# SSD mixer: z projection of the looped groups done as 512-wide matmuls, its two halves copied by ScalarE and added by VectorE, with the gate Silu and the squares scratch moved to suit

A Trainium2 kernel in raw Bass, reviewed for correctness before it was run.

## The reference

~~~python
import math
import jax, jax.numpy as jnp
from jax import lax
import numpy as np
D_MODEL = 1024
BATCH = 1
SEQ = 256
DEPTH = 2
N_MIXERS = 2
D_FF = 2816
NORM_EPS = 1e-6
N_NORMS = 6
MACARON_WEIGHT = 0.5
GLA_HEADS = 4
GLA_DK = D_MODEL // 2
GLA_DV = D_MODEL
GLA_HK = GLA_DK // GLA_HEADS
GLA_HV = GLA_DV // GLA_HEADS
GLA_RANK = 16
GLA_GATE_NORMALIZER = 16.0
GLA_CHUNK = 64
GLA_IN = 2 * GLA_DK + 2 * GLA_DV + GLA_RANK
SSD_EXPAND = 2
SSD_DI = SSD_EXPAND * D_MODEL
SSD_HEADDIM = 64
SSD_HEADS = SSD_DI // SSD_HEADDIM
SSD_STATE = 128
SSD_GROUPS = 8
SSD_HPG = SSD_HEADS // SSD_GROUPS
SSD_CONV = 4
SSD_CHUNK = 64
SSD_CONV_DIM = SSD_DI + 2 * SSD_GROUPS * SSD_STATE
SSD_IN = SSD_DI + SSD_CONV_DIM + SSD_HEADS
kernel_name = 'hybrid_gla_ssd_macaron_sandwich'
def rmsnorm(x, g):
    xf = x.astype(jnp.float32)
    y = xf * lax.rsqrt(jnp.mean(xf * xf, axis=-1, keepdims=True) + NORM_EPS)
    return (y * g.astype(jnp.float32)).astype(x.dtype)
def swiglu(h, w_gate, w_up, w_down):
    return (jax.nn.silu(h @ w_gate) * (h @ w_up)) @ w_down
def gla_mixer(h, w_in, w_gk2, b_gk, g_norm, w_out):
    f32 = jnp.float32
    bsz, t_len, _ = h.shape
    n = t_len // GLA_CHUNK
    proj = h @ w_in
    q, k, v, r, lr = jnp.split(proj, [GLA_DK, 2 * GLA_DK, 2 * GLA_DK + GLA_DV, 2 * GLA_DK + 2 * GLA_DV], axis=-1)
    gk = jax.nn.log_sigmoid((lr @ w_gk2 + b_gk).astype(f32)) / GLA_GATE_NORMALIZER
    qc = q.astype(f32).reshape(bsz, n, GLA_CHUNK, GLA_HEADS, GLA_HK) * (GLA_HK ** -0.5)
    kc = k.astype(f32).reshape(bsz, n, GLA_CHUNK, GLA_HEADS, GLA_HK)
    vc = v.astype(f32).reshape(bsz, n, GLA_CHUNK, GLA_HEADS, GLA_HV)
    gc = gk.reshape(bsz, n, GLA_CHUNK, GLA_HEADS, GLA_HK)
    b = jnp.cumsum(gc, axis=2)
    b_mid = b[:, :, GLA_CHUNK // 2:GLA_CHUNK // 2 + 1]
    q_in = qc * jnp.exp(b - b_mid)
    k_in = kc * jnp.exp(b_mid - b)
    causal = jnp.tril(jnp.ones((GLA_CHUNK, GLA_CHUNK), dtype=bool))
    scores = jnp.einsum('bcihd,bcjhd->bchij', q_in, k_in)
    scores = jnp.where(causal, scores, 0.0)
    o_intra = jnp.einsum('bchij,bcjhv->bcihv', scores, vc)
    b_last = b[:, :, -1]
    q_inter = qc * jnp.exp(b)
    k_state = kc * jnp.exp(b_last[:, :, None] - b)
    def step(state, xs):
        q_i, k_i, v_i, dec = xs
        o_i = jnp.einsum('bihd,bhdv->bihv', q_i, state)
        state = state * jnp.exp(dec)[..., None] + jnp.einsum('bjhd,bjhv->bhdv', k_i, v_i)
        return state, o_i
    s0 = jnp.zeros((bsz, GLA_HEADS, GLA_HK, GLA_HV), f32)
    xs = (jnp.moveaxis(q_inter, 1, 0), jnp.moveaxis(k_state, 1, 0), jnp.moveaxis(vc, 1, 0), jnp.moveaxis(b_last, 1, 0))
    _, o_inter = lax.scan(step, s0, xs)
    o = (o_intra + jnp.moveaxis(o_inter, 0, 1)).reshape(bsz, t_len, GLA_HEADS, GLA_HV)
    o = rmsnorm(o, g_norm.reshape(GLA_HEADS, GLA_HV)).reshape(bsz, t_len, GLA_DV)
    o = o.astype(h.dtype) * jax.nn.silu(r)
    return o @ w_out
def ssd_mixer(h, w_in, conv_w, conv_b, dt_bias, a_log, d_skip, g_norm, w_out):
    f32 = jnp.float32
    bsz, t_len, _ = h.shape
    n = t_len // SSD_CHUNK
    proj = h @ w_in
    z, xbc, dt = jnp.split(proj, [SSD_DI, SSD_DI + SSD_CONV_DIM], axis=-1)
    xbc = lax.conv_general_dilated(xbc, conv_w[:, None, :].astype(xbc.dtype), window_strides=(1,),
                                   padding=[(SSD_CONV - 1, 0)], dimension_numbers=('NWC', 'WIO', 'NWC'),
                                   feature_group_count=SSD_CONV_DIM)
    xbc = jax.nn.silu(xbc + conv_b)
    xs_, bm, cm = jnp.split(xbc, [SSD_DI, SSD_DI + SSD_GROUPS * SSD_STATE], axis=-1)
    dt = jax.nn.softplus(dt.astype(f32) + dt_bias.astype(f32))
    a = -jnp.exp(a_log.astype(f32)).reshape(SSD_GROUPS, SSD_HPG)
    x_c = xs_.astype(f32).reshape(bsz, n, SSD_CHUNK, SSD_GROUPS, SSD_HPG, SSD_HEADDIM)
    b_c = bm.astype(f32).reshape(bsz, n, SSD_CHUNK, SSD_GROUPS, SSD_STATE)
    c_c = cm.astype(f32).reshape(bsz, n, SSD_CHUNK, SSD_GROUPS, SSD_STATE)
    dt_c = dt.reshape(bsz, n, SSD_CHUNK, SSD_GROUPS, SSD_HPG)
    cs = jnp.cumsum(dt_c * a, axis=2)
    causal = jnp.tril(jnp.ones((SSD_CHUNK, SSD_CHUNK), dtype=bool))[:, :, None, None]
    seg = cs[:, :, :, None] - cs[:, :, None, :]
    decay = jnp.exp(jnp.where(causal, seg, -jnp.inf))
    cb = jnp.einsum('bcigs,bcjgs->bcijg', c_c, b_c)
    wmat = cb[..., None] * decay * dt_c[:, :, None]
    y_diag = jnp.einsum('bcijgh,bcjghp->bcighp', wmat, x_c)
    cs_last = cs[:, :, -1]
    w_state = jnp.exp(cs_last[:, :, None] - cs) * dt_c
    c_dec = jnp.exp(cs)
    def step(state, xs):
        c_i, cd_i, b_i, w_i, x_i, dl = xs
        y_i = jnp.einsum('blgs,bghps,blgh->blghp', c_i, state, cd_i)
        state = state * jnp.exp(dl)[..., None, None] + jnp.einsum('blgs,blgh,blghp->bghps', b_i, w_i, x_i)
        return state, y_i
    s0 = jnp.zeros((bsz, SSD_GROUPS, SSD_HPG, SSD_HEADDIM, SSD_STATE), f32)
    xs = (jnp.moveaxis(c_c, 1, 0), jnp.moveaxis(c_dec, 1, 0), jnp.moveaxis(b_c, 1, 0),
          jnp.moveaxis(w_state, 1, 0), jnp.moveaxis(x_c, 1, 0), jnp.moveaxis(cs_last, 1, 0))
    _, y_off = lax.scan(step, s0, xs)
    y = y_diag + jnp.moveaxis(y_off, 0, 1) + d_skip.astype(f32).reshape(SSD_GROUPS, SSD_HPG)[..., None] * x_c
    y = y.reshape(bsz, t_len, SSD_DI)
    y = y * jax.nn.silu(z.astype(f32))
    y = rmsnorm(y.reshape(bsz, t_len, SSD_GROUPS, SSD_DI // SSD_GROUPS),
                g_norm.reshape(SSD_GROUPS, SSD_DI // SSD_GROUPS)).reshape(bsz, t_len, SSD_DI)
    return y.astype(h.dtype) @ w_out
def setup_inputs(seed: int = 0) -> dict:
    key = jax.random.key(seed)
    ks = jax.random.split(key, 20)
    f32 = jnp.float32
    n_gla = (DEPTH + 1) // 2
    n_ssd = DEPTH // 2
    def nrm(k, shape, scale):
        return jax.random.normal(k, shape, f32) * scale
    x = nrm(ks[0], (BATCH, SEQ, D_MODEL), 1.0)
    ffn_w_gate = nrm(ks[1], (DEPTH, 2, D_MODEL, D_FF), D_MODEL ** -0.5)
    ffn_w_up = nrm(ks[2], (DEPTH, 2, D_MODEL, D_FF), D_MODEL ** -0.5)
    ffn_w_down = nrm(ks[3], (DEPTH, 2, D_FF, D_MODEL), D_FF ** -0.5)
    norm_gain = 1.0 + nrm(ks[4], (DEPTH, N_NORMS, D_MODEL), 0.05)
    gla_w_in = nrm(ks[5], (n_gla, D_MODEL, GLA_IN), D_MODEL ** -0.5)
    gla_w_gk2 = nrm(ks[6], (n_gla, GLA_RANK, GLA_DK), GLA_RANK ** -0.5)
    gla_b_gk = nrm(ks[7], (n_gla, GLA_DK), 0.1)
    gla_norm = 1.0 + nrm(ks[8], (n_gla, GLA_DV), 0.05)
    gla_w_out = nrm(ks[9], (n_gla, GLA_DV, D_MODEL), GLA_DV ** -0.5)
    ssd_w_in = nrm(ks[10], (n_ssd, D_MODEL, SSD_IN), D_MODEL ** -0.5)
    ssd_conv_w = nrm(ks[11], (n_ssd, SSD_CONV, SSD_CONV_DIM), SSD_CONV ** -0.5)
    ssd_conv_b = nrm(ks[12], (n_ssd, SSD_CONV_DIM), 0.05)
    dt0 = jnp.exp(jax.random.uniform(ks[13], (n_ssd, SSD_HEADS), f32, math.log(1e-3), math.log(0.1)))
    ssd_dt_bias = dt0 + jnp.log(-jnp.expm1(-dt0))
    ssd_A_log = jnp.log(jax.random.uniform(ks[14], (n_ssd, SSD_HEADS), f32, 1.0, 16.0))
    ssd_D = 1.0 + nrm(ks[15], (n_ssd, SSD_HEADS), 0.1)
    ssd_norm = 1.0 + nrm(ks[16], (n_ssd, SSD_DI), 0.05)
    ssd_w_out = nrm(ks[17], (n_ssd, SSD_DI, D_MODEL), SSD_DI ** -0.5)
    return {'x': x, 'ffn_w_gate': ffn_w_gate, 'ffn_w_up': ffn_w_up, 'ffn_w_down': ffn_w_down,
            'norm_gain': norm_gain, 'gla_w_in': gla_w_in, 'gla_w_gk2': gla_w_gk2, 'gla_b_gk': gla_b_gk,
            'gla_norm': gla_norm, 'gla_w_out': gla_w_out, 'ssd_w_in': ssd_w_in, 'ssd_conv_w': ssd_conv_w,
            'ssd_conv_b': ssd_conv_b, 'ssd_dt_bias': ssd_dt_bias, 'ssd_A_log': ssd_A_log, 'ssd_D': ssd_D,
            'ssd_norm': ssd_norm, 'ssd_w_out': ssd_w_out}
def reference(x, ffn_w_gate, ffn_w_up, ffn_w_down, norm_gain, gla_w_in, gla_w_gk2, gla_b_gk, gla_norm,
              gla_w_out, ssd_w_in, ssd_conv_w, ssd_conv_b, ssd_dt_bias, ssd_A_log, ssd_D, ssd_norm, ssd_w_out):
    for i in range(DEPTH):
        g = norm_gain[i]
        h = swiglu(rmsnorm(x, g[0]), ffn_w_gate[i, 0], ffn_w_up[i, 0], ffn_w_down[i, 0])
        x = x + MACARON_WEIGHT * rmsnorm(h, g[1])
        h = rmsnorm(x, g[2])
        j = i // N_MIXERS
        if i % N_MIXERS == 0:
            h = gla_mixer(h, gla_w_in[j], gla_w_gk2[j], gla_b_gk[j], gla_norm[j], gla_w_out[j])
        else:
            h = ssd_mixer(h, ssd_w_in[j], ssd_conv_w[j], ssd_conv_b[j], ssd_dt_bias[j], ssd_A_log[j],
                          ssd_D[j], ssd_norm[j], ssd_w_out[j])
        x = x + rmsnorm(h, g[3])
        h = swiglu(rmsnorm(x, g[4]), ffn_w_gate[i, 1], ffn_w_up[i, 1], ffn_w_down[i, 1])
        x = x + MACARON_WEIGHT * rmsnorm(h, g[5])
    return x
_drawn_inputs = setup_inputs
def setup_inputs(seed=0):
    import zlib
    import numpy as np
    out = dict(_drawn_inputs(seed))
    spreads = {}
    factors = {}
    for name, (base, spread) in spreads.items():
        noise = np.random.default_rng([zlib.crc32(name.encode()), seed]).standard_normal(out[name].shape)
        drawn = base * np.exp(spread * noise) if base else spread * noise
        out[name] = __import__('jax').numpy.asarray(drawn.astype(out[name].dtype))
    for name, factor in factors.items():
        out[name] = (out[name] * factor).astype(out[name].dtype)
    return out
~~~

## The kernel before

This version passed the check below.

Parts that the change does not touch are left out, as marked.

~~~python
import itertools
from contextlib import ExitStack
import concourse.bass as bass
from concourse import mybir
ALU = mybir.AluOpType
ACT = mybir.ActivationFunctionType
F32 = mybir.dt.float32
F32R = mybir.dt.float32r
P = 128
T = 256
NT = T // P
D = 1024
KD = D // P
D_FF = 2816
UW = 256
UNIT = KD * UW
NF = D_FF // UW
EPS = 1e-6
CH = 64
HPG = 4
HD = 64
GLA_H = 4
GLA_RANK = 16
SSD_G = 8
SSD_H = 32
DI = 2048
CONV = 4
NEVER = -1.0e30
SLOT_P1, SLOT_P2, SLOT_P3, SLOT_O = 0, 1, 2, 3
SLOT_DOWN = 2, 3
NQ = 4
QW = UNIT // NQ
CONST_IDENT, CONST_EPS, CONST_ALL = 2, 6, 13
SSD_WEIGHTS = 4
SSD_STEPS = 2
MASKED_FIRST, SPREAD_FIRST = 2, 4
GROUP_COLS = HPG * T
PHASES = [("ffn", 0, 0), ("gla", 0, 0), ("ffn", 0, 1), ("ffn", 1, 0), ("ssd", 0, 0), ("ffn", 1, 1)]
NPH = len(PHASES)
PAIRED = ("gla", "ssd")
# ... lines 41 to 104 left out
def trunk(nc, x, ffn_w_gate, ffn_w_up, ffn_w_down, norm_gain, gla_w_in, gla_w_gk2, gla_b_gk,
          gla_norm, gla_w_out, ssd_w_in, ssd_conv_w, ssd_conv_b, ssd_dt_bias, ssd_A_log, ssd_D,
          ssd_norm, ssd_w_out, out):
    with ExitStack() as ctx:
        def sb(name, shape, dt=F32):
            return ctx.enter_context(nc.sbuf_tensor(name, shape, dt))
        def sem(name):
            return ctx.enter_context(nc.semaphore(name))
# ... lines 113 to 127 left out
        wm = sb("wm", [P, NT, HPG, P])
        zf = sb("zf", [P, NT, 256])
        zs = sb("zs", [P, NT, 256])
        vs = sb("vs", [P, NT, 256])
        yn = sb("yn", [P, NT, 256])
        dtw = sb("dtw", [P, KD, SSD_H])
        sw = sb("sw", [P, KD, 2, SSD_H], F32R)
        ident = sb("ident", [P, P])
        tri = sb("tri", [P, P])
        ones = sb("ones", [P, P])
        zr = sb("zr", [P, P], F32R)
        pcol = sb("pcol", [P, 2, P])
        r_wide = vs[:, 0, :]
        sums, low_sums = fm, ca
        xtok = scr[:, 0, 0:512].rearrange("p (t n) -> p t n", t=NT)
        st = scr[:, 0, 512:1280].rearrange("p (c n) -> p c n", c=3)
        bcb = scr[:, 0, 1280:1664]
        halves = [scr[:, 1, o:o + 512] for o in (512, 1536)]
        zn = scr[:, 1, D:D + 512].rearrange("p (t n) -> p t n", t=NT)
        prow = zs[:, 0, 0:2 * P].rearrange("p (a n) -> p a n", a=2)
        lrw = exps[:, 0:KD * GLA_RANK].rearrange("p (k n) -> p k n", k=KD)
        wgk = xdt[0:GLA_RANK, :, :].rearrange("p t n -> p (t n)")
        lrT = dx[0:GLA_RANK, 0, :]
        dtT = xw[0:SSD_H, 0, :]
        csT = dx[0:SSD_H, 0, :]
        cs_rows = nc.dram_tensor("cs_rows", (SSD_H, T), F32, kind="Internal").ap()
        hb = sb("hb", [P, 3, SSD_H])
        dtv = sb("dtv", [P, 8, NT, SSD_H])
        edl = sb("edl", [P, 4, SSD_H])
        sm = sb("sm", [P, 48])
        minus_half = sb("minus_half", [P, NT])
        spare = sb("spare", [P, 1])
        ps = ctx.enter_context(nc.psum_tensor("ps", [P, 8, 512], F32))
        grow = zf[0:12 * KD, 0, 0:P]
        JUNK = scr[:, 1, 0:D]
        NORMED = scr[:, 0, :].rearrange("p (t d) -> p t d", t=NT)
        EPS_COL = {1.0: sm[:, 30:31], 0.5: sm[:, 31:32], 1.0 / 16: sm[:, 28:29]}
        DUMMY = sm[:, 29:30]
        SS = [[sm[:, 2 * t + n:2 * t + n + 1] for n in range(2)] for t in range(NT)]
# ... lines 167 to 170 left out
        GAINED = scr[:, 1, D:2 * D], scr[:, 0, D:2 * D]
        DT, DA, CS, CSL, WST, CDEC, TA, TB = range(8)
        NEG = DA
        A, B, C, E = 4, 5, 6, 7
# ... lines 175 to 200 left out
        r_row, lr_scaled, r_squared = sem("r_row"), sem("lr_scaled"), sem("r_squared")
        small_hi, small_lo, small_mm, small_out, dt_T = (sem(n) for n in (
            "small_hi", "small_lo", "small_mm", "small_out", "dt_T"))
        gla_mm, gla_dve, gla_act = sem("gla_mm"), sem("gla_dve"), sem("gla_act")
        ssd_mm, ssd_dve, ssd_act = sem("ssd_mm"), sem("ssd_dve"), sem("ssd_act")
        cs_copied, cs_stored, cs_causal, decay_done = (sem(n) for n in ("cs_copied", "cs_stored", "cs_causal", "decay_done"))
        cs_loaded = [sem(f"cs_loaded{g}") for g in range(SSD_G)]
        p1_out, p2_out, p3_out = sem("p1_out"), sem("p2_out"), sem("p3_out")
        conv_step, feat_done = sem("conv_step"), sem("feat_done")
        tok_T, tok_out, tok_mul = sem("tok_T"), sem("tok_out"), sem("tok_mul")
        e_mm, e_out, w_done = sem("e_mm"), sem("e_out"), sem("w_done")
        upd_mm, state_done = sem("upd_mm"), sem("state_done")
        in_mm, off_mm = sem("in_mm"), sem("off_mm")
        y_done, y_sq, y_out, yn_done = sem("y_done"), sem("y_sq"), sem("y_out"), sem("yn_done")
        zs_done, zn_out = sem("zs_done"), sem("zn_out")
        yT_mm, yT_hi, yT_lo = sem("yT_mm"), sem("yT_hi"), sem("yT_lo")
        root_y = sem("root_y")
        gate_half = sem("gate_half")
        joined, skipped = sem("joined"), sem("skipped")
        root_step, root_pool = sem("root_step"), sem("root_pool")
        def gain_row(j):
            return norm_gain.rearrange("l n d -> (l n) d")[j:j + 1, :].broadcast_to([P, D])
        block = ctx.enter_context(nc.Block())
        @block.sync
        def _(sp):
            def at(value):
                return value if isinstance(value, int) else sp.snap(value)
            def cols(w, col, n=UW):
                return w.rearrange("(k p) n -> p k n", p=P)[:, :, bass.ds(col, n)]
            def load_cols(slot, w, col, count):
                dst = raw[:, slot, :].rearrange("p (k n) -> p k n", k=KD)
                src = cols(w, at(col))
                if count is not None:
                    sp.wait_ge(lo_done[slot], count)
                for h in (1, 0):
                    ks = slice(h * KD // 2, (h + 1) * KD // 2)
                    sp.dma_start(dst[:, ks, :], src[:, ks, :]).then_inc(loaded[slot], 16)
            def load_two(slot, w, col0, col1, count):
                dst = raw[:, slot, :].rearrange("p (k c n) -> p k c n", k=KD, c=2)
                starts = at(col0), at(col1)
                if count is not None:
                    sp.wait_ge(lo_done[slot], count)
                for c, col in enumerate(starts):
                    sp.dma_start(dst[:, :, c, :], cols(w, col, P)).then_inc(loaded[slot], 16)
            def load_rows(slot, w, row, count):
                dst = raw[:, slot, :].rearrange("p (j n) -> p j n", j=2)
                starts = at(row), at(row + P)
                if count is not None:
                    sp.wait_ge(lo_done[slot], count)
                for j in (1, 0):
                    sp.dma_start(dst[:, j, :], w[bass.ds(starts[j], P), :]).then_inc(loaded[slot], 16)
            def quarter(w, slot, q):
                dst = raw[:, slot, :].rearrange("p (k n) -> p k n", k=KD)
                ks = slice(2 * q, 2 * q + 2)
                sp.dma_start(dst[:, ks, :], cols(w, 0)[:, ks, :]).then_inc(first_in[q], 16)
            def load_gate_up(wg, colg, wu, colu, unit, h):
                ks = slice(h * KD // 2, (h + 1) * KD // 2)
                sp.wait_ge(gu_lo, unit * 4 + (2 * h - 2))
                for slot, w, col in ((0, wg, at(colg)), (1, wu, at(colu))):
                    dst = raw[:, slot, :].rearrange("p (k n) -> p k n", k=KD)
                    sp.dma_start(dst[:, ks, :], cols(w, col)[:, ks, :]).then_inc(gu_loaded[h], 16)
            def load_first(ph, slot):
                if ph == NPH:
                    return
                kind, layer, which = PHASES[ph]
                if kind == "ffn":
                    wg, wu = ffn_w_gate[layer, which], ffn_w_up[layer, which]
                    for s in range(2):
                        if used_before(ph, s):
                            sp.wait_ge(lo_done[s], used_before(ph, s))
                    load_gate_up(wg, 0, wu, 0, gate_units_before(ph), slot)
                    return
# ... lines 273 to 363 left out
        def _(pool):
# ... lines 365 to 406 left out
            def side_products(g):
                G = groups_before("ssd")
# ... lines 409 to 431 left out
            def norm_root(kind, g):
                G = groups_before(kind)
# ... lines 434 to 489 left out
        def _(act):
# ... lines 491 to 704 left out
            def gla_start(ph, n0):
                unit = gate_units_before(ph)
                def pair_out(t):
                    act.wait_ge(gu_mm, unit * 2 + t + 1)
                    act.wait_ge(r_done, NT * ph + t + 1)
                    act.activation(zf[:, t, :], ps[:, t, 0:UW], ACT.Copy, scale=RPRE[t]).then_inc(p2_out, 1)
                    act.wait_ge(r_squared, 1)
                    act.activation(vs[:, t, :], ps[:, t, UW:2 * UW], ACT.Copy, scale=R2[:, t:t + 1]).then_inc(p3_out, 1)
                hi(SLOT_P3, n0[SLOT_P3])
                pair_out(0)
# ... lines 715 to 745 left out
            def ssd_start(ph, n0):
                unit = gate_units_before(ph)
                def pair_out(t):
                    act.wait_ge(gu_mm, unit * 2 + t + 1)
                    act.activation(zf[:, t, :], ps[:, t, 0:UW], ACT.Copy).then_inc(p3_out, 1)
                    act.activation(zn[:, t, :], ps[:, t, UW:2 * UW], ACT.Copy).then_inc(zn_out, 1)
                def feature_out(slot, count, c, out, done):
                    act.wait_ge(tile_mm[slot], count * 2 + c + 1)
                    act.activation(out, ps[:, A + c, 0:T], ACT.Copy).then_inc(done, 1)
                act.wait_ge(small_mm, 2)
# ... lines 756 to 781 left out
            def mixer(ph, kind, n):
                G = groups_before(kind)
# ... lines 784 to 786 left out
                def body(g, proj, scan, outp):
# ... lines 788 to 792 left out
                    tail = scan and not proj
                    def gate_silu():
                        if not first:
                            if ssd:
                                act.wait_ge(y_done, g - 1)
                            else:
                                act.wait_ge(y_out, 2 * (g - 1 + G))
                        act.wait_ge(p3_out if ssd else p2_out, 2 * (g - 1 + G) + 2)
                        act.activation(zs[:, :, :], zf[:, :, :], ACT.Silu).then_inc(zs_done, 1)
                    def feature(o, c):
                        act.wait_ge(conv_step, 16 * o + (16 if c > 1 else 8))
                        tile = 2 * o + c if c < 2 else o + 8 * c
                        act.activation(fm[:, c, :], ca[:, c, :], ACT.Silu,
                                       bias=pcol[:, 1, bass.ds(tile, 1)]).then_inc(feat_done, 1)
                    def squares(by_tile=False):
                        for t in range(NT):
                            if by_tile and t == 1:
                                act.wait_ge(y_done, g + 1)
                            act.activation(JUNK[:, t * 256:(t + 1) * 256], yn[:, t, :] if ssd else ps[:, A + t, 0:256],
                                           ACT.Square, accum_out=sm[:, 8 + t:9 + t]).then_inc(y_sq, 1)
                    def p3_tile(o, t, bank):
                        act.wait_ge(tile_mm[SLOT_P3], (o + n0[SLOT_P3]) * 2 + t + 1)
                        act.activation((zf if ssd else vs)[:, t, :], ps[:, bank, 0:T], ACT.Copy,
                                       scale=1.0 if ssd else R2[:, t:t + 1]).then_inc(p3_out, 1)
                    def y_root():
                        act.wait_ge(y_sq, 2 * (g - 1 + G) + 2)
                        for t in range(NT):
                            act.activation(sm[:, 26 + t:27 + t], sm[:, 8 + t:9 + t], ACT.Sqrt, scale=1.0 if ssd else R2[:, t:t + 1],
                                           bias=EPS_COL[1.0 / 16]).then_inc(root_y, 1)
                    second = ssd and isinstance(g, int) and g == 2
                    if scan and not tail and not (ssd and first) and not second:
                        gate_silu()
                    if proj:
                        if not ssd:
                            act.wait_ge(feat_done, 4 * (g + G))
                        if scan and ssd and not first and not second:
                            halves_out(SLOT_P1, g + n0[SLOT_P1], A, p1_out, 4 * (g - 2) - 2)
                        else:
                            tiles_out(SLOT_P1, g + n0[SLOT_P1], A,
                                      [feat[:, c, CONV - 1:] if ssd else ca[:, c, :] for c in range(2)], p1_out)
                    def transposed(bank):
                        act.wait_ge(yT_mm, g - 2 + G + 1)
                        par = 0 if scan else 1
                        for j in range(2):
                            act.activation(hT[:, par, j, 0, :], ps[:, bank if scan or j == 0 else B, j * T:(j + 1) * T], ACT.Copy,
                                           scale=pcol[:, 1, bass.ds(2 * g + (gain0 - 4 + j), 1)]).then_inc(yT_hi, 1)
                    if outp and (proj or not scan) and not second:
                        transposed(C)
                    def rows_out():
                        act.wait_ge(tok_T, g - 1 + G + 1)
                        act.wait_ge(tok_mul, 2 * (g - 1))
                        act.wait_ge(skipped, g - 1)
                        act.activation(xtok[:, :, :].rearrange("p t n -> p (t n)"), ps[:, E, :], ACT.Copy).then_inc(tok_out, 1)
                    if scan and not second and not (tail and ssd):
                        act.wait_ge(tok_T, g - 1 + G + 1)
# ... lines 848 to 888 left out
                    if scan and ssd:
                        act.wait_ge(e_mm, g - 1 + G + 1)
                        act.activation(bcb[:, :], ps[:, B if tail else C, 0:384], ACT.Copy).then_inc(e_out, 1)
                    if first and ssd:
                        hi(SLOT_P1, g + n0[SLOT_P1] + 1)
                        gate_silu()
                        act.wait_ge(zs_done, G + 1)
                        act.activation(zf[:, :, :], zn[:, :, :], ACT.Copy).then_inc(p3_out, 2)
                        decays(g)
                        tiles_out(SLOT_P2, g + n0[SLOT_P2], 0, [feat[:, 2 + c, CONV - 1:] for c in range(2)], p2_out)
# ... lines 899 to 904 left out
                    if ahead and not ssd:
                        act.wait_ge(p2_out, 2 * (g + G) + 2)
                        act.activation(xtok, zf[:, :, :], ACT.Silu).then_inc(zs_done, 1)
                        act.activation(DUMMY, EPS_COL[1.0], ACT.Sqrt)
                        hi_out_last(n, n0)
# ... lines 910 to 941 left out
                        act.wait_ge(tok_mul, 2 * g)
                        act.wait_ge(skipped, g)
                        act.activation(xtok[:, :, :].rearrange("p t n -> p (t n)"), ps[:, E, :], ACT.Copy).then_inc(tok_out, 1)
                        act.activation(DUMMY, EPS_COL[1.0], ACT.Sqrt)
                    if scan and not early:
                        if ssd:
                            act.wait_ge(y_done, g)
                        squares(tail and ssd)
                    if ahead or tail:
                        y_root()
                    if tail:
                        for q in range(0 if ssd else 1, 2):
                            gate_up_hi(gate_units_before(ph + 1), q, ph + 1)
                    if not scan:
                        for q in range(2, NQ):
                            gate_up_hi(gate_units_before(ph + 1), q, ph + 1)
                    if ahead:
                        p3_tile(g, 0, C)
                    elif proj:
                        tiles_out(SLOT_P3, g + n0[SLOT_P3], 2 if paired_first else C,
                                  [(zf if ssd else vs)[:, t, :] for t in range(2)], p3_out,
                                  (1.0, 1.0) if ssd else [R2[:, t:t + 1] for t in range(2)])
                    if paired_first:
                        hi(*out_unit(g - 1, n, n0))
                pipeline(act, n, body)
            act.dma_start(grow, norm_gain.rearrange("l n (k c) -> (l n k) c", c=P)).then_inc(grow_in, 16)
            act.wait_ge(consts, CONST_EPS)
            boundary(0)
            for ph, (kind, layer, which) in enumerate(PHASES):
                if kind == "ffn":
                    ffn(ph)
                elif kind == "gla":
                    gla_start(ph, first_use(ph))
                    mixer(ph, kind, GLA_H)
                else:
                    ssd_start(ph, first_use(ph))
                    mixer(ph, kind, SSD_G)
                boundary(ph + 1)
        @block.vector
        def _(dve):
            step = Links(dve, dve_step)
            def lo(slot, count):
                dve.wait_ge(hi_done[slot], count + 1)
                low_part(slot, slice(0, UNIT)).then_inc(lo_done[slot], 1)
            def lo_last(count):
                dve.wait_ge(hi_done[SLOT_P3], count + 1)
                dve.tensor_tensor(ws[:, SLOT_P1, 1, :], raw[:, SLOT_P3, :], ws[:, SLOT_P1, 0, :].bitcast(F32),
                                  ALU.subtract).then_inc(lo_done[SLOT_P3], 1)
            def lo_half(slot, count, h):
                dve.wait_ge(hi_done[slot], count + 1)
                c = slice(h * D, (h + 1) * D)
                ins = low_part(slot, c)
                if h == 1:
                    ins.then_inc(lo_done[slot], 1)
            def low_part(slot, cols):
                return dve.tensor_tensor(ws[:, slot, 1, cols], raw[:, slot, cols], ws[:, slot, 0, cols].bitcast(F32),
                                         ALU.subtract)
# ... lines 999 to 1018 left out
            def x_update(b, t, n):
                c = slice(n * 512, (n + 1) * 512)
                dve.wait_ge(post_read, 4 * (b - 1) + 2 * t + n + 1)
                dve.scalar_tensor_tensor(out=xres[:, t, c], in0=GAINED[t][:, c], scalar=RPOST[t], in1=xres[:, t, c],
                                         op0=ALU.mult, op1=ALU.add).then_inc(x_ready, 1)
            def pre_root(b, t):
                dve.wait_ge(sq_pre, NT * b + t + 1)
# ... lines 1026 to 1067 left out
            def hidden_wide(unit, n):
# ... lines 1069 to 1071 left out
                dve.wait_ge(low_copied, 2 * n + 1)
                dve.tensor_tensor(gate, ps[:, A:A + 2, 0:T], low_sums[:, 0:2, :], ALU.add).then_inc(h_done, 1)
                dve.wait_ge(h_done, unit * 2 + 1)
                dve.tensor_tensor(gate, gate, r, ALU.mult).then_inc(gate_scaled, 1)
                dve.wait_ge(low_copied, 2 * n + 2)
                dve.tensor_tensor(up, ps[:, A + 2:A + 4, 0:T], low_sums[:, 2:4, :], ALU.add).then_inc(h_done, 1)
                dve.wait_ge(h_done, unit * 2 + 2)
                dve.tensor_tensor(up, up, r, ALU.mult).then_inc(up_scaled, 1)
# ... lines 1080 to 1287 left out
            def ssd_start(ph, n0):
# ... lines 1289 to 1314 left out
                G = groups_before("ssd")
# ... lines 1316 to 1328 left out
            def mixer(ph, kind, n):
                G = groups_before(kind)
# ... lines 1331 to 1364 left out
                def body(g, proj, scan, outp):
# ... lines 1366 to 1386 left out
                    def x_convolved(between=None):
                        dve.wait_ge(p1_out, c0 + 2)
                        dve.wait_ge(feat_done, 4 * (g + G))
                        convolution(g, 0, range(CONV // 2))
# ... lines 1391 to 1452 left out
                    if scan:
                        if not first:
                            dve.wait_ge(yT_mm, g - 1 + G)
                        if ssd:
# ... lines 1457 to 1461 left out
                            if tail:
                                dve.wait_ge(zs_done, g - 1 + G + 1)
                                dve.tensor_tensor(yn[:, 0, :], yn[:, 0, :], zs[:, 0, :], ALU.mult).then_inc(y_done, 1)
                            dve.wait_ge(off_mm, g - 1 + G + 1)
                            dve.tensor_tensor(by_head(vs[:, 1, :]), by_head(ps[:, B, 0:256]), heads(dtv[:, CDEC, 1, hs]),
# ... lines 1467 to 1470 left out
                            if tail:
                                dve.tensor_tensor(yn[:, 1, :], yn[:, 1, :], zs[:, 1, :], ALU.mult).then_inc(y_done, 1)
                            else:
                                dve.tensor_tensor(y_all, y_all, zs[:, :, :].rearrange("p t n -> p (t n)"),
# ... lines 1475 to 1483 left out
                    if first and ssd:
                        dve.wait_ge(p1_out, c0 + 2)
                        dve.wait_ge(feat_done, 4 * (g + G))
                        convolution(g, 0)
                    if second:
                        dve.wait_ge(p2_out, c0 + 2)
                        convolution(g, 2)
                        norm(g, tail)
                    elif ssd and proj and scan and not first and not ahead:
                        for c in range(2, 4):
                            join(g, c, c0)
                        convolution(g, 2, wide=True)
                    if proj and not ahead:
                        lo(SLOT_P2, g + n0[SLOT_P2] + 1)
                    if first and ssd:
                        norm(g, tail)
                    if ssd and ahead:
                        lo_half(*out_unit(g - 1, n, n0), 0)
                    if ssd and tail:
                        lo_half(*out_unit(n - 1, n, n0), 0)
                    if scan and not (first and ssd) and not second:
                        norm(g, ahead or tail)
                    if ssd and tail:
                        lo_half(*out_unit(n - 1, n, n0), 1)
                    if first and ssd:
                        dve.wait_ge(p2_out, c0 + 2)
                        convolution(g, 2)
                    if scan and proj and not ahead and not (ssd and first):
                        lo(*out_unit(g - 1, n, n0))
                    if not scan:
                        for q in range(0 if ssd else 1, NQ - 2):
                            gate_up_lo(gate_units_before(ph + 1), q)
                body(0, True, False, False)
                body(1, True, True, False)
                if ssd:
                    body(2, True, True, True)
                    with dve.Fori(3, n - 1) as g:
                        step.body(g, 3, SSD_STEPS)
                        body(g, True, True, True)
# ... lines 1523 to 1544 left out
        def _(pe):
# ... lines 1546 to 1556 left out
            def rows_half(slot, par, n, ready, last):
# ... lines 1558 to 1564 left out
                if last:
                    mm.then_inc(y_half, 1)
            def down_half(slot, par, t, n, first=False, last=False, second=None, middle=None,
                          js=(0, 1)):
                for j in js:
                    if j == 1 and second is not None:
                        pe.wait_ge(yT_lo, second)
                    if j == 1 and middle is not None:
                        middle()
# ... lines 1574 to 1578 left out
                if n == 1:
                    if js[-1] == 1:
                        mm.then_inc(tile_mm[slot], 1)
                elif last:
                    mm.then_inc(y_half, 1)
# ... lines 1584 to 1602 left out
            def parts_by_weight(low, tile):
# ... lines 1604 to 1609 left out
                for k in range(KD):
                    tile(k, 0, 0, k == 0, False)
                    tile(k, 0, 1, False, False)
                pe.wait_ge(lo_done[low[0]], low[1] + 1)
                for k in range(KD):
                    mm = tile(k, 1, 0, False, k == KD - 1)
                return mm
            def feature_tiles(slot, banks, columns=(0, 1), free=None, low=None):
                for c in columns:
                    if free is not None:
                        pe.wait_ge(free[0], free[1] + c + 1)
                    def tile(k, of_w, of_x, start, stop):
                        off = k * UW + c * P
                        return pe.matmul(ps[:, banks + c, 0:T], ws[:, slot, of_w, off:off + P], xT[:, k, of_x, :],
                                         start=start, stop=stop, skip_group_check=True)
                    parts_by_weight(low if c == columns[0] else None, tile).then_inc(tile_mm[slot], 1)
            def wide_tiles(slot, banks, columns=(0, 1), free=None, low=None):
                for c in columns:
                    if free is not None:
                        pe.wait_ge(free[0], free[1] + c + 1)
                    def weights(k, b):
                        return ws[:, slot, b, k * UW + c * P:k * UW + (c + 1) * P]
                    for k in range(KD):
                        pe.matmul(ps[:, banks + c, :], weights(k, 0), xT[:, k, :, :].rearrange("p a n -> p (a n)"),
                                  start=(k == 0), stop=False, skip_group_check=True)
                    if low is not None and c == columns[0]:
                        pe.wait_ge(lo_done[low[0]], low[1] + 1)
                    for k in range(KD):
                        mm = pe.matmul(ps[:, banks + c, 0:T], weights(k, 1), xT[:, k, 0, :], start=False,
                                       stop=(k == KD - 1), skip_group_check=True)
                    mm.then_inc(tile_mm[slot], 1)
            def token_tiles(slot, banks, tiles=(0, 1), home=None, low=None):
                for t in tiles:
                    def tile(k, of_w, of_x, start, stop):
                        return pe.matmul(ps[:, banks + t, 0:UW], xT[:, k, of_x, t * P:(t + 1) * P],
                                         ws[:, slot if home is None else home, of_w, k * UW:(k + 1) * UW],
                                         start=start, stop=stop, skip_group_check=True)
                    parts_by_weight(low if t == tiles[0] else None, tile).then_inc(tile_mm[slot], 1)
            def open_banks(banks):
                zeros = zr[:, :].rearrange("p (o n) -> p o n", o=1).broadcast_to([P, 4, P])
                for b in banks:
                    pe.matmul(ps[:, b, :].rearrange("p (o n) -> p o n", o=4), zr[:, :], zeros, start=True,
                              stop=False, skip_group_check=True)
            def split(slot, count):
                pe.wait_ge(lo_done[slot], count + 1)
            def high(slot, count):
                pe.wait_ge(hi_done[slot], count + 1)
                return slot, count
            def first_pair(ph, between=None):
                units = gate_units_before(ph)
                def part(t, k, a, b, stop=False):
                    return pe.matmul(ps[:, t, :].rearrange("p (s n) -> p s n", s=2), xT[:, k, a, t * P:(t + 1) * P],
                                     ws[:, 0:2, b, k * UW:(k + 1) * UW], start=(k + a + b == 0), stop=stop,
                                     skip_group_check=True)
                for t, q in itertools.product(range(NT), range(NQ)):
                    ks = (2 * q, 2 * q + 1)
                    end = q == NQ - 1
# ... lines 1667 to 1695 left out
            def ffn(ph):
# ... lines 1697 to 1760 left out
                def down_ready(unit, t, slot, count):
                    pe.wait_ge(lo_done[slot], count + 1)
                    pe.wait_ge(hT_ready, unit * 2 + t + 1)
                def body(u, slot, count, par, first=False):
# ... lines 1765 to 1846 left out
            def ssd_start(ph, n0):
                G = groups_before("ssd")
# ... lines 1849 to 1902 left out
            def mixer(ph, kind, n):
                G = groups_before(kind)
                n0 = first_use(ph)
                ssd = kind == "ssd"
                def body(g, proj, scan, outp):
# ... lines 1908 to 1990 left out
                    if paired_first:
                        low = high(SLOT_P2, g + n0[SLOT_P2])
                        pe.wait_ge(p2_out, 2)
                        pe.wait_ge(p3_out, 2)
                        token_tiles(SLOT_P2, 0, low=low)
                    if scan and proj:
                        pe.wait_ge(feat_done, 4 * (g - 1 + G) + (2 if ssd else 4))
                        pe.wait_ge(p3_out, 2 * (g - 1 + G) + 2)
                        rows(g - 1)
                    if proj and not first:
                        low = high(SLOT_P2, g + n0[SLOT_P2])
                        if second:
                            feature_tiles(SLOT_P2, A, (0,), (p1_out, c0), low)
                            pe.wait_ge(p3_out, c0)
                            transpose_rows(C)
                            feature_tiles(SLOT_P2, A, (1,), (p1_out, c0))
                        elif ssd:
                            pe.wait_ge(p1_out, c0 + 2)
                            (feature_tiles if ahead else wide_tiles)(SLOT_P2, A, low=low)
                        else:
                            pe.wait_ge(p1_out, c0 + 2)
                            token_tiles(SLOT_P2, A, low=low)
                    if scan and proj:
# ... lines 2014 to 2016 left out
                    if first and ssd:
                        low = high(SLOT_P2, g + n0[SLOT_P2])
                        pe.wait_ge(zn_out, 2)
                        feature_tiles(SLOT_P2, 0, (0,), low=low)
                        pe.wait_ge(p1_out, c0 + 2)
                    if outp and proj:
                        add_output(g - 2)
# ... lines 2024 to 2031 left out
                    if tail:
                        pe.wait_ge(p3_out, 2 * (g - 1 + G) + 1)
                        transpose_rows(C)
                    if scan:
# ... lines 2036 to 2044 left out
                        if ssd:
                            pe.matmul(ps[:, E, 0:256], bcb[:, 0:P], xw[:, 0, :], start=True, stop=True,
                                      skip_group_check=True).then_inc(upd_mm, 1)
                            pe.wait_ge(w_done, 2 * (g - 1 + G) + 2)
                        else:
                            pe.matmul(ps[:, E, 0:256], xw[:, 0, 0:P], vs[:, 0, :], start=True, stop=True,
                                      skip_group_check=True).then_inc(upd_mm, 1)
                        if paired_first:
                            low = high(SLOT_P3, g + n0[SLOT_P3])
                            token_tiles(SLOT_P3, 2, (0,), low=low)
                            pe.wait_ge(w_done, 2)
                            pe.wait_ge(p1_out, c0 + 2)
                        if tail:
                            pe.wait_ge(p3_out, 2 * (g - 1 + G) + 2)
                        if ssd:
                            for t in range(NT):
# ... lines 2061 to 2067 left out
                            pe.matmul(ps[:, B, 0:256], fm[:, 3, P:2 * P], st[:, 0, :], start=True, stop=True,
                                      skip_group_check=True).then_inc(off_mm, 1)
                        else:
                            for t in range(NT):
# ... lines 2072 to 2074 left out
                            pe.matmul(ps[:, B, 0:256], fm[:, 2, P:2 * P], st[:, 0, :], start=False, stop=True,
                                      skip_group_check=True).then_inc(off_mm, 1)
                    if tail and ssd:
                        add_output(n - 2)
# ... lines 2079 to 2087 left out
                            pe.wait_ge(feat_done, 4 * (g + G) + 2)
                            rows(g)
                            token_tiles(SLOT_P3, C, (0,), SLOT_P1, low)
                        else:
                            token_tiles(SLOT_P3, C, (0,), SLOT_P1, low)
                            pe.wait_ge(feat_done, 4 * (g + G) + 2)
                            rows(g)
                        pe.wait_ge(y_out, 2 * (g - 1 + G) + 2)
                        scores(g, B)
                        token_tiles(SLOT_P3, A - 1, (1,), SLOT_P1)
                    elif paired_first:
                        token_tiles(SLOT_P3, 2, (1,))
                    elif first:
                        feature_tiles(SLOT_P2, 0, (1,))
                    elif proj:
                        low = high(SLOT_P3, g + n0[SLOT_P3])
                        if scan:
                            pe.wait_ge(state_done, G + g if ssd else g)
                        token_tiles(SLOT_P3, C, low=low)
                pipeline(pe, n, body)
            def warm(count):
                zeros = zr[:, :].rearrange("p (o n) -> p o n", o=1).broadcast_to([P, 4, P])
                for _ in range(count):
                    pe.matmul(ps[:, 0, :].rearrange("p (o n) -> p o n", o=4), zr[:, :], zeros, start=True, stop=True,
                              skip_group_check=True)
            pe.wait_ge(consts, CONST_IDENT + 1)
            warm(5)
            pe.wait_ge(grow_in, 16)
            pe.transpose(ps[:, 3, 0:12 * KD], grow, ident[0:12 * KD, 0:12 * KD]).then_inc(gains_T, 1)
            x_transposed(0, 0)
            warm(5)
            for ph, (kind, layer, which) in enumerate(PHASES):
                if kind == "ffn":
                    ffn(ph)
                else:
                    n0 = first_use(ph)
                    if kind == "gla":
# ... lines 2125 to 2129 left out
_INS = ["x", "ffn_w_gate", "ffn_w_up", "ffn_w_down", "norm_gain", "gla_w_in", "gla_w_gk2", "gla_b_gk", "gla_norm",
        "gla_w_out", "ssd_w_in", "ssd_conv_w", "ssd_conv_b", "ssd_dt_bias", "ssd_A_log", "ssd_D", "ssd_norm",
        "ssd_w_out"]
def kernel(**inputs):
# ... lines 2134 to 2138 left out
    for name in _INS:
        a = np.ascontiguousarray(inputs[name])
        arrays[f"in_{name}"] = a
        args.append(nc.dram_tensor(f"in_{name}", a.shape, mybir.dt.from_np(a.dtype), kind="ExternalInput").ap())
    args.append(nc.dram_tensor("out_y", (1, T, D), F32, kind="ExternalOutput").ap())
# ... lines 2144 to 2147 left out
~~~

## The change

For the SSD groups inside the loop, the z projection now streams the high and low parts of the weights as one 512-column moving operand. Each token tile therefore needs 16 matmuls in place of 24. ScalarE copies each full bank into a new scratch view `zw`, and VectorE adds the two halves into `zf` and raises `p3_out`. The gate Silu moves between the two P1 half copies so that ScalarE need not wait for that sum at the top of the body, and the SSD squares get their own scratch because `zw` covers the old one.

~~~diff
--- before.py
+++ after.py
@@ -142,8 +142,10 @@
         xtok = scr[:, 0, 0:512].rearrange("p (t n) -> p t n", t=NT)
         st = scr[:, 0, 512:1280].rearrange("p (c n) -> p c n", c=3)
         bcb = scr[:, 0, 1280:1664]
         halves = [scr[:, 1, o:o + 512] for o in (512, 1536)]
+        zw = scr[:, 1, :].rearrange("p (t n) -> p t n", t=NT)[:, :, 0:512]
+        squared = scr[:, 0, 1664:1920]
         zn = scr[:, 1, D:D + 512].rearrange("p (t n) -> p t n", t=NT)
         prow = zs[:, 0, 0:2 * P].rearrange("p (a n) -> p a n", a=2)
         lrw = exps[:, 0:KD * GLA_RANK].rearrange("p (k n) -> p k n", k=KD)
         wgk = xdt[0:GLA_RANK, :, :].rearrange("p t n -> p (t n)")
@@ -215,8 +217,9 @@
         zs_done, zn_out = sem("zs_done"), sem("zn_out")
         yT_mm, yT_hi, yT_lo = sem("yT_mm"), sem("yT_hi"), sem("yT_lo")
         root_y = sem("root_y")
         gate_half = sem("gate_half")
+        z_halves = sem("z_halves")
         joined, skipped = sem("joined"), sem("skipped")
         root_step, root_pool = sem("root_step"), sem("root_pool")
         def gain_row(j):
             return norm_gain.rearrange("l n d -> (l n) d")[j:j + 1, :].broadcast_to([P, D])
@@ -807,9 +810,10 @@
                     def squares(by_tile=False):
                         for t in range(NT):
                             if by_tile and t == 1:
                                 act.wait_ge(y_done, g + 1)
-                            act.activation(JUNK[:, t * 256:(t + 1) * 256], yn[:, t, :] if ssd else ps[:, A + t, 0:256],
+                            act.activation(squared if ssd else JUNK[:, t * 256:(t + 1) * 256],
+                                           yn[:, t, :] if ssd else ps[:, A + t, 0:256],
                                            ACT.Square, accum_out=sm[:, 8 + t:9 + t]).then_inc(y_sq, 1)
                     def p3_tile(o, t, bank):
                         act.wait_ge(tile_mm[SLOT_P3], (o + n0[SLOT_P3]) * 2 + t + 1)
                         act.activation((zf if ssd else vs)[:, t, :], ps[:, bank, 0:T], ACT.Copy,
@@ -819,15 +823,18 @@
                         for t in range(NT):
                             act.activation(sm[:, 26 + t:27 + t], sm[:, 8 + t:9 + t], ACT.Sqrt, scale=1.0 if ssd else R2[:, t:t + 1],
                                            bias=EPS_COL[1.0 / 16]).then_inc(root_y, 1)
                     second = ssd and isinstance(g, int) and g == 2
-                    if scan and not tail and not (ssd and first) and not second:
+                    looped = ssd and scan and proj and not first and not second
+                    if scan and not tail and not (ssd and first) and not second and not looped:
                         gate_silu()
                     if proj:
                         if not ssd:
                             act.wait_ge(feat_done, 4 * (g + G))
                         if scan and ssd and not first and not second:
-                            halves_out(SLOT_P1, g + n0[SLOT_P1], A, p1_out, 4 * (g - 2) - 2)
+                            halves_out(SLOT_P1, g + n0[SLOT_P1], A, p1_out, 4 * (g - 2) - 2, (0,))
+                            gate_silu()
+                            halves_out(SLOT_P1, g + n0[SLOT_P1], A, p1_out, 4 * (g - 2) - 2, (1,))
                         else:
                             tiles_out(SLOT_P1, g + n0[SLOT_P1], A,
                                       [feat[:, c, CONV - 1:] if ssd else ca[:, c, :] for c in range(2)], p1_out)
                     def transposed(bank):
@@ -956,8 +963,12 @@
                         for q in range(2, NQ):
                             gate_up_hi(gate_units_before(ph + 1), q, ph + 1)
                     if ahead:
                         p3_tile(g, 0, C)
+                    elif looped:
+                        for t in range(NT):
+                            act.wait_ge(tile_mm[SLOT_P3], (g + n0[SLOT_P3]) * 2 + t + 1)
+                            act.activation(zw[:, t, :], ps[:, C + t, :], ACT.Copy).then_inc(z_halves, 1)
                     elif proj:
                         tiles_out(SLOT_P3, g + n0[SLOT_P3], 2 if paired_first else C,
                                   [(zf if ssd else vs)[:, t, :] for t in range(2)], p3_out,
                                   (1.0, 1.0) if ssd else [R2[:, t:t + 1] for t in range(2)])
@@ -1500,8 +1511,12 @@
                     if ssd and ahead:
                         lo_half(*out_unit(g - 1, n, n0), 0)
                     if ssd and tail:
                         lo_half(*out_unit(n - 1, n, n0), 0)
+                    if ssd and proj and scan and not first and not second and not ahead:
+                        dve.wait_ge(z_halves, 2 * (g - 2))
+                        zh = zw[:, :, :].rearrange("p t (a n) -> p t a n", a=2)
+                        dve.tensor_tensor(zf[:, :, :], zh[:, :, 0, :], zh[:, :, 1, :], ALU.add).then_inc(p3_out, 2)
                     if scan and not (first and ssd) and not second:
                         norm(g, ahead or tail)
                     if ssd and tail:
                         lo_half(*out_unit(n - 1, n, n0), 1)
@@ -1644,8 +1659,21 @@
                         return pe.matmul(ps[:, banks + t, 0:UW], xT[:, k, of_x, t * P:(t + 1) * P],
                                          ws[:, slot if home is None else home, of_w, k * UW:(k + 1) * UW],
                                          start=start, stop=stop, skip_group_check=True)
                     parts_by_weight(low if t == tiles[0] else None, tile).then_inc(tile_mm[slot], 1)
+            def wide_tokens(slot, banks, low):
+                for t in range(NT):
+                    out = ps[:, banks + t, :].rearrange("p (a n) -> p a n", a=2)
+                    cols = slice(t * P, (t + 1) * P)
+                    for k in range(KD):
+                        if k == 0 and t == 0:
+                            pe.wait_ge(lo_done[low[0]], low[1] + 1)
+                        pe.matmul(out, xT[:, k, 0, cols], ws[:, slot, :, k * UW:(k + 1) * UW], start=(k == 0), stop=False,
+                                  skip_group_check=True)
+                    for k in range(KD):
+                        mm = pe.matmul(ps[:, banks + t, 0:UW], xT[:, k, 1, cols], ws[:, slot, 0, k * UW:(k + 1) * UW],
+                                       start=False, stop=(k == KD - 1), skip_group_check=True)
+                    mm.then_inc(tile_mm[slot], 1)
             def open_banks(banks):
                 zeros = zr[:, :].rearrange("p (o n) -> p o n", o=1).broadcast_to([P, 4, P])
                 for b in banks:
                     pe.matmul(ps[:, b, :].rearrange("p (o n) -> p o n", o=4), zr[:, :], zeros, start=True,
@@ -2102,9 +2130,12 @@
                     elif proj:
                         low = high(SLOT_P3, g + n0[SLOT_P3])
                         if scan:
                             pe.wait_ge(state_done, G + g if ssd else g)
-                        token_tiles(SLOT_P3, C, low=low)
+                        if ssd and scan and not second and not first:
+                            wide_tokens(SLOT_P3, C, low)
+                        else:
+                            token_tiles(SLOT_P3, C, low=low)
                 pipeline(pe, n, body)
             def warm(count):
                 zeros = zr[:, :].rearrange("p (o n) -> p o n", o=1).broadcast_to([P, 4, P])
                 for _ in range(count):
~~~

## The check

The check is the build for the chip, then a run in the instruction-level simulator with its race detector on. The run must end, and the outputs must be finite and agree with the reference within bounds. The ways it can end:

A. it passes
B. a data race: two accesses to the same memory (SBUF, PSUM or DRAM) that nothing orders, a PSUM bank conflict among them
C. a semaphore race: a wait that different increments can meet, or an increment or clear that is not ordered with a wait and can change what the wait sees
D. deadlock or hang: instructions wait on each other for ever, whether the build finds the cycle, the simulator stops, or the run times out
E. NaN or inf turns up in an output or on the way
F. wrong values: finite, but they differ from the reference by more than the check allows
G. a read of memory that was never written or still holds another tile's data, or an access out of bounds
H. the build refuses the kernel: no space, an operand or instruction that the hardware rules do not allow, or a check of the builder such as low-precision accumulation
I. the chip stops the program with an error

## The review, before the run

**Arithmetic.** `wide_tokens` puts x_hi·w_hi in columns 0:256 and x_hi·w_lo in 256:512, then adds x_lo·w_hi to 0:256. The VectorE sum gives the same three terms as `parts_by_weight`. The k=0 matmul opens all 512 columns with `start`, so the narrow second pass accumulates onto written columns. `wide_tiles` already has this shape, and `first_pair` already streams a `[P, 2, 256]` slice of `ws`. An output of 512 fp32 is exactly one bank.

**Weights.** `high(SLOT_P3, ...)` waits for the high part. The `lo_done` wait precedes the first matmul, which is needed because that matmul reads both parts. `tile_mm[SLOT_P3]` still rises by two per group.

**Banks C and E, now 512 wide.** The visible readers before P3 are the 0:384 `bcb` copy, the `transposed(C)` copies, the full-width copy of E into `xtok` and the state read of E. They come earlier in the chain that ends at `state_done`. Reuse in the next body goes through `pe.wait_ge(p3_out, 2 * (g - 1 + G) + 2)`. VectorE raises it only after both `z_halves` increments, so ScalarE's reads are covered transitively.

**`z_halves` counts.** ScalarE adds 2 per looped body, g = 3..6. VectorE waits for 2·(g−2): 2, 4, 6, 8, which is exact. The ahead body takes `p3_tile` on ScalarE and is excluded on VectorE. On TensorE the ahead branch comes first. The three conditions agree.

**`p3_out` with two incrementing engines.**
- ScalarE raises it through body 2, VectorE in bodies 3 to 6, and ScalarE again from body 7.
- VectorE's first increment follows `z_halves`, which ScalarE raises after its body 2 increments.
- ScalarE resumes only after `gate_silu` in body 7 has waited for VectorE's last increment.

The totals stay 2 per group, so no wait can be met by the wrong increment.

**`zf`.** VectorE writes group g after `z_halves`, which ScalarE raises after the body's `gate_silu` has read group g−1. The next Silu waits on `p3_out`.

**`zw`.** It covers scr[1] columns 0:512 and 1024:1536. `halves` are 512:1024 and 1536:2048, so they are disjoint. `zn` (1024:1536) is last read in the first body. `JUNK` overlaps `zw`, and the SSD squares have been moved off it. ScalarE rewrites `zw` only after its `gate_silu` has waited for the `p3_out` of the add that read it.

**`squared`.** Columns 1664:1920 of scr[0] start where `bcb` ends. Both token tiles write the same 256 columns back to back, and nobody reads them. This is write after write on one in-order engine.

**Deadlock.**
- VectorE in body g now waits for P3(g), placed after its y work and before `norm`.
- P3(g) needs `state_done` and the high and low parts of P3. The rest of VectorE's body after the new wait is visible, and it holds no low part of P3.
- ScalarE's copy sits behind `squares`, which needs `y_done` of g, already raised.
- The Silu in body g+1 needs VectorE's add in body g, which sits behind `lo(SLOT_P2, ...)` for group g+1. ScalarE must make that high part in body g. The call's place is not shown, but the pattern of preparing g+1 in body g supports it.
- `norm` and the output weights' low part come after the add, and nothing before the add needs them.

**Moved Silu.** `p1_out` of column 1 still follows it. Column 0's copy keeps its own waits. `zs` reuse is still guarded by `y_done, g - 1`.

**Least trust.** Three places rest on code not shown or on the detector. They are the extra column argument to `halves_out`, the double write of `squared`, and the place of the P2 high part relative to the new cross-engine wait. Each has a plausible closure.

A 0.80, B 0.07, C 0.02, D 0.05, E 0.01, F 0.02, G 0.01, H 0.02, I 0.00

Forecast: A

## The result

The version failed with a data race.

~~~text
RaceCondition: Single-core race (core 0)
WRITE(scr) without proper synchronization with prior op WRITE(scr) which is Activation instruction #576, but this WRITE is only synchronized with Activation instructions through #564.
Prior Instruction I-1989 : ACT Activation wait:S[y_done]>=1 out=[dt.float32@scr_set+1664:[[4096, 128], [1, 256]], dt.float32@sm_set+8:[[48, 128], [1, 1]]] in=[dt.float32@yn_set:[[512, 128], [1, 256]], 0, 1, 0] func=ActivationFunctionType.Square  update:S[y_sq]++1
Current Instruction I-1990 : ACT Activation out=[dt.float32@scr_set+1664:[[4096, 128], [1, 256]], dt.float32@sm_set+9:[[48, 128], [1, 1]]] in=[dt.float32@yn_set+256:[[512, 128], [1, 256]], 0, 1, 0] func=ActivationFunctionType.Square  update:S[y_sq]++1
~~~

## The repair

A later version passed the same check. Against the failing version:

~~~diff
--- before.py
+++ after.py
@@ -138,19 +138,19 @@
         zr = sb("zr", [P, P], F32R)
         pcol = sb("pcol", [P, 2, P])
         r_wide = vs[:, 0, :]
         sums, low_sums = fm, ca
         xtok = scr[:, 0, 0:512].rearrange("p (t n) -> p t n", t=NT)
         st = scr[:, 0, 512:1280].rearrange("p (c n) -> p c n", c=3)
         bcb = scr[:, 0, 1280:1664]
         halves = [scr[:, 1, o:o + 512] for o in (512, 1536)]
         zw = scr[:, 1, :].rearrange("p (t n) -> p t n", t=NT)[:, :, 0:512]
-        squared = scr[:, 0, 1664:1920]
+        squared = scr[:, 0, 768:1280].rearrange("p (t n) -> p t n", t=NT)
         zn = scr[:, 1, D:D + 512].rearrange("p (t n) -> p t n", t=NT)
         prow = zs[:, 0, 0:2 * P].rearrange("p (a n) -> p a n", a=2)
         lrw = exps[:, 0:KD * GLA_RANK].rearrange("p (k n) -> p k n", k=KD)
         wgk = xdt[0:GLA_RANK, :, :].rearrange("p t n -> p (t n)")
         lrT = dx[0:GLA_RANK, 0, :]
         dtT = xw[0:SSD_H, 0, :]
         csT = dx[0:SSD_H, 0, :]
         cs_rows = nc.dram_tensor("cs_rows", (SSD_H, T), F32, kind="Internal").ap()
         hb = sb("hb", [P, 3, SSD_H])
@@ -805,19 +805,19 @@
                     def feature(o, c):
                         act.wait_ge(conv_step, 16 * o + (16 if c > 1 else 8))
                         tile = 2 * o + c if c < 2 else o + 8 * c
                         act.activation(fm[:, c, :], ca[:, c, :], ACT.Silu,
                                        bias=pcol[:, 1, bass.ds(tile, 1)]).then_inc(feat_done, 1)
                     def squares(by_tile=False):
                         for t in range(NT):
                             if by_tile and t == 1:
                                 act.wait_ge(y_done, g + 1)
-                            act.activation(squared if ssd else JUNK[:, t * 256:(t + 1) * 256],
+                            act.activation(squared[:, t, :] if ssd else JUNK[:, t * 256:(t + 1) * 256],
                                            yn[:, t, :] if ssd else ps[:, A + t, 0:256],
                                            ACT.Square, accum_out=sm[:, 8 + t:9 + t]).then_inc(y_sq, 1)
                     def p3_tile(o, t, bank):
                         act.wait_ge(tile_mm[SLOT_P3], (o + n0[SLOT_P3]) * 2 + t + 1)
                         act.activation((zf if ssd else vs)[:, t, :], ps[:, bank, 0:T], ACT.Copy,
                                        scale=1.0 if ssd else R2[:, t:t + 1]).then_inc(p3_out, 1)
                     def y_root():
                         act.wait_ge(y_sq, 2 * (g - 1 + G) + 2)
                         for t in range(NT):
~~~

## Which parts matter

Each of these was run through the same check:

- only the part of the repair at lines 147 to 147 (from `squared = scr[:, 0, 1664:1920]`) of the failing version: was refused by the build ("AssertionError: activation free size mismatch: AP[0] has 512 elements per partition, AP[1] has 256 elements per partition /   line 977, in mixer: pipeline(act, n, body) /   line 77, in pipeline: body(1, True, True, False)")
- only the part of the repair at lines 814 to 814 (from `act.activation(squared if ssd else JUNK[:, t * 256:(t + 1) * 256],`) of the failing version: was refused by the build ("IndexError: too many indices for AP: access pattern is 2-dimensional, but 3 were indexed /   line 977, in mixer: pipeline(act, n, body) /   line 77, in pipeline: body(1, True, True, False)")

## Why

**The fault.** The change gives the SSD squares a scratch of one tile's width, `squared = scr[:, 0, 1664:1920]`. It uses that scratch for both token tiles: `act.activation(squared if ssd else JUNK[:, t * 256:(t + 1) * 256],` stands in a loop over `t`, and `squared` does not depend on `t`. The line it replaced wrote `JUNK[:, t * 256:(t + 1) * 256]`, which is 0:256 for t = 0 and 256:512 for t = 1. The two writes used to be disjoint and now cover the same bytes.

**The message.** Both instructions have `scr_set+1664` and 256 columns as their main output. They differ in their input (`yn_set`, then `yn_set+256`) and in their accumulator column (`sm_set+8`, then `sm_set+9`). They are therefore t = 0 and t = 1 of one `squares` call.

The first carries `wait:S[y_done]>=1`, which fits `act.wait_ge(y_done, g)` with g = 1, the call in `body(1, True, True, False)`. The second carries no wait. ScalarE is known to be ordered only behind its own instructions up to #564, while the first write is #576. The detector does not take program order between these two ScalarE instructions as completion, so it reports two unordered writes.

In the tail call the second tile does wait, on `act.wait_ge(y_done, g + 1)`. That semaphore is raised by VectorE's multiply, which in the lines shown does not wait for ScalarE's first square. It would not obviously order the pair either (not run).

**The repair.** Two lines change and work as one.
- `squared = scr[:, 0, 768:1280].rearrange("p (t n) -> p t n", t=NT)` makes the scratch 512 columns wide, as two tiles of 256.
- `squared[:, t, :] if ssd else ...` gives each tile its own half.

The writes become 768:1024 and 1024:1280, so there is no overlap left to order. The move is also forced by size: from 1664 to the end at 2048 only 384 columns remain, and 512 are needed. The new place lies over `st[:, 1, :]` and `st[:, 2, :]`. The SSD matmul that is shown reads `st[:, 0, :]`, which is 512:768, and the repaired version passed with the detector on.

The runs of single parts do not separate the two lines. Each alone was refused by the build: the first because a 512-element output met a 256-element input, the second because a 2-dimensional view was indexed with three indices. The two must be made together for the kernel to build.

**Cure or silence.** The repair removes the shared bytes themselves. In the lines shown, `squared` appears only as an output and the sums go to separate `sm` columns, so the contested data is scratch that nobody there reads.

**What has nothing to do with it.** `wide_tokens`, `zw`, `z_halves`, the VectorE add and the moved `gate_silu` are untouched by the repair, and the repaired version passed. The failing body is not even a looped one. The change reached it because `zw` took over part of `JUNK` and the SSD squares were moved off it in every body.

**Not settled.** Which wait gave the order through #564 cannot be read from the lines shown. A wait on `y_sq` between the tiles, for `2 * (g - 1 + G) + 1`, should also order the writes, at the price of a stall (not run).

## On a chip

No harm to the output is to be expected: in the code shown nothing reads `squared`, and the sums that are used go to `sm` columns 8 and 9, which do not overlap. This rests on the code; the Trainium skill's VectorE page does measure stale values when a ScalarE accumulator output feeds the next instruction with no semaphore between them, so the checker's rule has substance, but nothing shown measures two overlapping ScalarE writes.

## The review in hindsight

The review found the exact place and let it go. The step that went wrong is "Both token tiles write the same 256 columns back to back, and nobody reads them. This is write after write on one in-order engine." It took issue order as enough for the race detector and dead data as exempt, and checked neither.

The kernel itself shows the stricter rule. ScalarE waits on its own increments in `y_root`, `act.wait_ge(y_sq, 2 * (g - 1 + G) + 2)`, and on its own Silu in `act.wait_ge(zs_done, G + 1)`. The replaced line spent a separate slice per tile, `JUNK[:, t * 256:(t + 1) * 256]`, on data that was equally dead. With no wait between t = 0 and t = 1 outside the tail, those lines pointed to B.

"Least trust" did list "the double write of `squared`", but the forecast stayed at A with 0.07 on B. Its account of `z_halves`, `p3_out`, `zw` and the banks is consistent with the repaired version passing with those lines unchanged.

## What to carry to other kernels

When a scratch output is moved or narrowed, check that successive instructions still write separate bytes, even if the data is never read and both run on one engine. The race detector reported two back-to-back ScalarE writes to the same columns because no semaphore ordered them. If a per-iteration slice is replaced by a fixed one, look for a wait that covers the earlier instruction's completion, or an explicit drain, before the bytes are written again. If a slice per iteration is kept, look for the same wait where a slice is reused, and check what else lives in the new place. A wait on some other engine's progress need not give that order.
